# A change to a kernel

A Trainium2 kernel in raw Bass. Each change is traced through the code before it is run; then its result is given, and at the end why.

## The inputs

From the reference program:

~~~python
D_MODEL = 2048
BATCH = 1
SEQ = 256
DEPTH = 1
EPS = 1e-6
Q_BLOCK = 128
NEG = -1e30
MLA_HEADS = 8
MLA_Q_RANK = 512
MLA_KV_RANK = 256
MLA_NOPE = 128
MLA_ROPE = 64
MLA_V = 128
ROPE_THETA = 10000.0
NSA_HEADS = 16
NSA_KV_GROUPS = 2
NSA_HPG = NSA_HEADS // NSA_KV_GROUPS
NSA_DK = 64
NSA_DV = 64
CMP_LEN = 32
CMP_STRIDE = 16
CMP_HIDDEN = 256
SEL_LEN = 64
SEL_TOPK = 16
WINDOW = 512
FORCE_BONUS = 1e4
NSA_KV_WIDTH = NSA_KV_GROUPS * (NSA_DK + NSA_DV)
MIX_WIDTH = MLA_HEADS * MLA_V + NSA_HEADS * NSA_DV
MLP_HIDDEN = 4 * D_MODEL
IN_SIZES = (MLA_Q_RANK, MLA_KV_RANK, MLA_ROPE, NSA_HEADS * NSA_DK,
            NSA_KV_WIDTH, NSA_KV_WIDTH, NSA_KV_WIDTH, 3 * NSA_HEADS)
IN_WIDTH = sum(IN_SIZES)
kernel_name = "hybrid_mla_nsa_block"
_drawn_inputs = setup_inputs
def setup_inputs(seed: int = 0) -> dict:
    key = jax.random.key(seed)
    ks = jax.random.split(key, 24)
    f32 = jnp.float32
    def w(k, shape, fan_in):
        return jax.random.normal(k, shape, f32) * (fan_in ** -0.5)
    def gain(k, shape):
        return 1.0 + 0.02 * jax.random.normal(k, shape, f32)
    L = DEPTH
    return {
        "x": jax.random.normal(ks[0], (BATCH, SEQ, D_MODEL), f32),
        "positions": jnp.broadcast_to(jnp.arange(SEQ, dtype=jnp.int32), (BATCH, SEQ)),
        "attn_norm_w": gain(ks[1], (L, D_MODEL)),
        "w_in": w(ks[2], (L, D_MODEL, IN_WIDTH), D_MODEL),
        "mla_q_norm_w": gain(ks[3], (L, MLA_Q_RANK)),
        "mla_w_uq": w(ks[4], (L, MLA_Q_RANK, MLA_HEADS * (MLA_NOPE + MLA_ROPE)), MLA_Q_RANK),
        "mla_kv_norm_w": gain(ks[5], (L, MLA_KV_RANK)),
        "mla_w_ukv": w(ks[6], (L, MLA_KV_RANK, MLA_HEADS * (MLA_NOPE + MLA_V)), MLA_KV_RANK),
        "cmp_pos_k": 0.1 * jax.random.normal(ks[7], (L, CMP_LEN, NSA_DK), f32),
        "cmp_pos_v": 0.1 * jax.random.normal(ks[8], (L, CMP_LEN, NSA_DV), f32),
        "cmp_w1_k": w(ks[9], (L, CMP_LEN * NSA_DK, CMP_HIDDEN), CMP_LEN * NSA_DK),
        "cmp_w2_k": w(ks[10], (L, CMP_HIDDEN, NSA_DK), CMP_HIDDEN),
        "cmp_w1_v": w(ks[11], (L, CMP_LEN * NSA_DV, CMP_HIDDEN), CMP_LEN * NSA_DV),
        "cmp_w2_v": w(ks[12], (L, CMP_HIDDEN, NSA_DV), CMP_HIDDEN),
        "mla_out_norm_w": gain(ks[13], (L, MLA_HEADS * MLA_V)),
        "nsa_out_norm_w": gain(ks[14], (L, NSA_HEADS * NSA_DV)),
        "w_o": w(ks[15], (L, MIX_WIDTH, D_MODEL), MIX_WIDTH),
        "mlp_norm_w": gain(ks[16], (L, D_MODEL)),
        "w_up": w(ks[17], (L, D_MODEL, MLP_HIDDEN), D_MODEL),
        "w_down": w(ks[18], (L, MLP_HIDDEN, D_MODEL), MLP_HIDDEN),
        "final_norm_w": gain(ks[19], (D_MODEL,)),
    }
def setup_inputs(seed=0):
    import zlib
    import numpy as np
    out = dict(_drawn_inputs(seed))
    spreads = {}
    factors = {'mla_q_norm_w': 5.986,
     'mla_kv_norm_w': 3.747,
     'cmp_pos_k': 8.0,
     'mla_out_norm_w': 5.162,
     'nsa_out_norm_w': 5.519,
     'mlp_norm_w': 3.818,
     'final_norm_w': 2.929}
    for name, (base, spread) in spreads.items():
        noise = np.random.default_rng([zlib.crc32(name.encode()), seed]).standard_normal(out[name].shape)
        drawn = base * np.exp(spread * noise) if base else spread * noise
        out[name] = __import__('jax').numpy.asarray(drawn.astype(out[name].dtype))
    for name, factor in factors.items():
        out[name] = (out[name] * factor).astype(out[name].dtype)
    return out
~~~

## The kernel

This version passes the check below. Parts that the changes do not touch are left out, as marked.

~~~python
from contextlib import ExitStack
import numpy as np
import concourse.bass as bass
from concourse import mybir
F32 = mybir.dt.float32
F32R = mybir.dt.float32r
I32 = mybir.dt.int32
ALU = mybir.AluOpType
ACT = mybir.ActivationFunctionType
AX = mybir.AxisListType
P = 128
T, D = 256, 2048
TT = T // P
KT = D // P
EPS = 1e-6
QR, KVR, NOPE, ROPE, MH, MV = 512, 256, 128, 64, 8, 128
NH, NG, DK = 16, 2, 64
CMP_LEN, CMP_STRIDE, CMP_HID = 32, 16, 256
NC = (T - CMP_LEN) // CMP_STRIDE + 1
# ... lines 20 to 41 left out
CMP = (21, 23, 25, 27)
A_IN = (22, 24, 26, 28, 29, 30, 31, 32)
RAW, SPLIT = 4, 2
G = 8
# ... lines 46 to 109 left out
def build(nc, a, out):
    with ExitStack() as ctx:
        def seq(base, *specs):
            made = []
            for name, shape, dt in specs:
                made.append(nc.alloc_sbuf_tensor_at(name, shape, dt, offset=base))
                base += (4 * int(np.prod(shape[1:])) + 31) // 32 * 32
            return (*made, base)
# ... lines 118 to 120 left out
        w_hi, w_lo, raw, F_AT = seq(W_AT, ("w_hi", [P, SPLIT, 2048], F32R), ("w_lo", [P, SPLIT, 2048], F32R),
# ... lines 122 to 141 left out
        s_sum = s_both[:, :, :, 1, :]
# ... lines 143 to 156 left out
        ident, wcols, ones, r1, r1q, rc, rm, rn, ssq, root_w, A_AT = seq(
# ... lines 158 to 177 left out
        k2l, qpe, C_END = seq(L_AT, ("k2l", [P, 4, T], F32R), ("qpe", [P, TT, MH * ROPE], F32))
# ... lines 179 to 181 left out
        qpr, v_sb, Q_AT = seq(C_END, ("qpr", [P, TT, MH * ROPE], F32), ("v_sb", [P, TT, MH * MV], F32))
        assert Q2_END <= C_END + 4 * TT * MH * ROPE
        qh, knT, kpT, kpe, R_AT = seq(
            Q_AT, ("qh", [P, MH, T], F32R), ("knT", [P, MH, T], F32), ("kpT", [P, T], F32R), ("kpe", [P, TT, 2 * ROPE], F32))
        knL, e = seq(Q_AT + 4 * MH * T, ("knL", [P, MH, T], F32R))
# ... lines 187 to 192 left out
        assert e == R_AT
        di, prm0, _ = seq(L_AT, ("di", [P, SEEN], I32), ("prm0", [KT, P], F32))
# ... lines 195 to 208 stand in the diff
        flat = ps[:, :, :].rearrange("p b n -> p (b n)")
        def bank(b, n=512, p0=0, p1=P):
            return ps[p0:p1, b, 0:n]
        def pairs(ap):
            return ap.rearrange("p (k t) -> p k t", k=2)
        def sems(*names):
            return [ctx.enter_context(nc.semaphore(n)) for n in names]
        x_in = sems("x_in0", "x_in1", "x_in2", "x_in3")
        x_first, = sems("x_first")
        raw_in = sems(*[f"raw_in{n}" for n in range(RAW)])
        prm0_in, prm_in, cst_in, w2_in, h_in, fw_in, stored = sems("prm0_in", "prm_in", "cst_in", "w2_in", "h_in", "fw_in", "stored")
        hi_done, half_hi, lo_done, w_used, w_half = sems("hi_done", "half_hi", "lo_done", "w_used", "w_half")
        first_done, head_in, head_hi, head_lo = sems("first_done", "head_in", "head_hi", "head_lo")
        next_in, = sems("next_in")
        act_free, dve_free = sems("act_free", "dve_free")
# ... lines 224 to 227 left out
        c_norm, kpe_ok, qpe_out, qpr_ok, qn_out, kn_out, v_out = sems(
            "c_norm", "kpe_ok", "qpe_out", "qpr_ok", "qn_out", "kn_out", "v_out")
        kv_t, kv_out, qp_t, qp_out, blk_f, blk_hi, blk_ok = sems(
            "kv_t", "kv_out", "qp_t", "qp_out", "blk_f", "blk_hi", "blk_ok")
        v_zero, v_pad, half_ok = sems("v_zero", "v_pad", "half_ok")
        vc_hi, vc_ok = sems("vc_hi", "vc_ok")
        half_lo, = sems("half_lo")
        g_low, g_sum, v_rest = sems("g_low", "g_sum", "v_rest")
        qn_lo, kh_ok, kn_lo, kp_lo, qs_hi, qs_lo = sems("qn_lo", "kh_ok", "kn_lo", "kp_lo", "qs_hi", "qs_lo")
        kd_ok, gexp, gate_ok, q_in, q_hi, q_lo, k_hi, rbc_ok, rr_t, rr_ok = sems(
            "kd_ok", "gexp", "gate_ok", "q_in", "q_hi", "q_lo", "k_hi", "rbc_ok", "rr_t", "rr_ok")
        g_sq, g_in, g_th, g_ok, g_t, g_turned, k_t, k_ok = sems(
            "g_sq", "g_in", "g_th", "g_ok", "g_t", "g_turned", "k_t", "k_ok")
        cs_t, cs_in, cs_sub, cs_exp, pc_ok, cb_ok = sems("cs_t", "cs_in", "cs_sub", "cs_exp", "pc_ok", "cb_ok")
        bias_ok, score_t, score_m, exp_ok, prob_ok, pt_t, pt_out, o_t = sems(
# ... lines 243 to 256 stand in the diff
        win = a["w_in"][0].rearrange("(k p) n -> p k n", p=P)
        uq = a["mla_w_uq"][0].rearrange("(k p) (h e) -> p k h e", p=P, e=NOPE + ROPE)
# ... lines 259 to 262 left out
        dn = a["w_down"][0].rearrange("(g k p) n -> p g k n", p=P, g=G)
# ... lines 264 to 290 left out
        def columns(c, half):
            n = int(np.prod(chunk(c)[1]))
            return (0, n) if half is None else (half * n // 2, (half + 1) * n // 2)
        LOOP0 = MLP0 + 8
        assert raw_slot(LOOP0) == 0 and split_slot(LOOP0) == 0
        def loads(c):
            return sum(len(chunk(k)[0]) for k in range(c % RAW, c + 1, RAW))
        def up_at(g, i):
            return 2 * (8 * g - 8 + i)
# ... lines 300 to 306 stand in the diff
            return 2 * (2 + 8 * (g - 1) + 2 * p + 2 if g else 1 + p // 2)
        def spent(n):
            return LOOP0 + n + 1
        x_rows = a["x"][0].rearrange("(t p) d -> t p d", p=P)
        o_rows = out[0].rearrange("(t p) d -> t p d", p=P)
        block = ctx.enter_context(nc.Block())
        TABLE = [(a[name][0].rearrange("(r p) -> r p", p=P), row, n) for name, row, n in (
# ... lines 314 to 318 left out
        def _(sp):
            sp.dma_start(prm0[:, :], a["attn_norm_w"][0].rearrange("(r p) -> r p", p=P)).then_inc(prm0_in, 16)
# ... lines 321 to 324 left out
            for c in range(LOOP0):
# ... lines 326 to 328 left out
                dst = raw[:, raw_slot(c), 0:b * w].rearrange("p (b w) -> p b w", b=b)
# ... lines 330 to 340 left out
                if c == RAW - 1:
                    for src, row, n in TABLE:
                        sp.dma_start(prm[row - KT:row - KT + n, :], src).then_inc(prm_in, 16)
                    sp.dma_start(posi[:, :], a["positions"].rearrange("b (t p) -> p (b t)", p=P),
                                  allow_slow_non_contiguous=True).then_inc(cst_in, 16)
                    sp.dma_start(invf[:, :], a["inv_freq"].rearrange("(o d) -> o d", o=1).broadcast_to((P, HALF))).then_inc(cst_in, 16)
                    for twice in range(2):
                        sp.dma_start(w2k[:, :, twice, :], a["cmp_w2_k"][0].rearrange("(k p) n -> p k n", p=P)).then_inc(w2_in, 16)
                    sp.dma_start(w2v[:, :, :], a["cmp_w2_v"][0].rearrange("(k p) n -> p k n", p=P)).then_inc(w2_in, 16)
                if c == WO_M + 4:
                    sp.wait_ge(y_lo, MH)
                    for t in range(TT):
                        sp.dma_start(h_sb[:, t, :], x_rows[t]).then_inc(h_in, 16)
            def place_free(n):
                if n < RAW:
# ... lines 356 to 361 stand in the diff
                sp.dma_start(dst, dn[:, g, k:k + 2, 1024 * half:1024 * half + 1024]).then_inc(raw_in[n % RAW], 16)
            for g in range(1, G):
                for i in range(8):
# ... lines 365 to 386 stand in the diff
                sp.dma_start(o_rows[1][:, part], h_sb[:, 1, part]).then_inc(stored, 16)
            sp.wait_ge(stored, 16 * 6)
        @block.gpsimd
        def _(pool):
            chain = [0]
            def link(ins):
                chain[0] += 1
                ins.then_inc(pool_c, 1)
                pool.wait_ge(pool_c, chain[0])
            link(pool.memset(ident[:, :], 0.0))
            link(pool.affine_select(out=ident[:, :], in_=ident[:, :], compare_op=ALU.not_equal, fill=1.0, base=0,
# ... lines 398 to 443 left out
            for i, off in enumerate((0, 128, 64, 192, 256, 384, 512, 640)):
                src = kv_sb[:, :, off:off + DK].unsqueeze(2).broadcast_to((P, TT, 2, DK))
# ... lines 446 to 467 left out
            for i in range(len(STEPS) + LAG + 1):
# ... lines 469 to 476 left out
                if i == NMLA:
                    pool.wait_ge(w_used, WO_M)
# ... lines 479 to 488 left out
                for u in range(15):
                    if LASTSTEP[u] + LAG + 1 == i:
# ... lines 491 to 496 stand in the diff
                pool.tensor_tensor(h_sb[:, t, 0:1024], h_sb[:, t, 0:1024], fw[:, 0:1024], ALU.mult).then_inc(weighted, 1)
        def queries(part):
            high = (q2a, q2b)[part // 2][:, :, 2 * (part % 2):2 * (part % 2) + 2, :]
            return high, qfa[:, :, :] if part < 2 else qfb[:, part % 2, :, :]
        def sums_ready(eng, t, group, last):
            if t == 0:
                eng.wait_ge(first_done, group + 1)
            else:
                eng.wait_ge(w_used, last + 1)
        @block.scalar
        def _(act):
# ... lines 508 to 510 left out
            act.activation(sink[:, 0:1], ones[:, :], ACT.Copy).then_inc(warm, 1)
# ... lines 512 to 559 left out
            for t in range(TT):
# ... lines 561 to 563 left out
                for i, (lo, hi) in enumerate(((0, QR), (QR, QR + KVR))):
                    act.wait_ge(ssq_ok, n)
                    n += 1
                    act.activation(sink[:, lo:hi], c_sb[:, t, lo:hi], ACT.Square,
                                   accum_out=ssq[:, 2 + 2 * i + t:3 + 2 * i + t]).then_inc(ssq_ok, 1)
# ... lines 569 to 589 left out
            for i, b0 in ((0, 2), (1, 4)):
# ... lines 591 to 594 left out
                if i:
                    for j in range(2):
                        act.wait_ge(kv_t, 1 + j)
                        src = pairs(bank(6 + j))
# ... lines 599 to 616 left out
            def slot(i):
# ... lines 618 to 634 left out
                for n in range(SOFT[i - 1], SOFT[i - 1] + both) if both else ():
# ... lines 636 to 638 left out
                    act.activation(p[:, P:SEEN], p[:, P:SEEN], ACT.Exp, scale=-1.0, bias=nmax[:, n, 1:2],
                                   accum_out=den[:, n, 1:2]).then_inc(exp_ok, 1)
# ... lines 641 to 645 left out
            for kind, i in PLAN:
# ... lines 647 to 685 left out
                elif kind == "c":
                    act.wait_ge(q_in, i + 1)
                    high, full = queries(i)
                    for e in range(2):
                        r = slice(64 * e, 64 * e + 64)
                        act.activation(high[r, e, :, :], full[r, :, :], ACT.Copy).then_inc(q_hi, 1)
            def turned_hi(k):
                act.wait_ge(ht_t, k + 1)
                act.activation(xT[:, 0, k, :], bank(4 + k % 4, T), ACT.Copy,
# ... lines 695 to 699 left out
            def weights_hi(n, g, i, c0, done):
                act.wait_ge(raw_in[n % RAW], landed(n))
                if n < RAW:
                    act.wait_ge(w_used, LOOP0 - 1 + n % 2)
                act.activation(high4[:, n % RAW, c0:2048], raw[:, n % RAW, c0:2048], ACT.Copy).then_inc(done, 1)
# ... lines 705 to 717 stand in the diff
                act.wait_ge(ready, count)
                act.activation(hid[:, blocks, :], hid[:, blocks, :], ACT.Relu).then_inc(hid_ok, 1)
                act.wait_ge(hid_ok, 2 * n - 1)
                act.activation(hid[:, blocks, :], hid[:, blocks, :], ACT.Square).then_inc(hid_ok, 1)
            def first_copy(half):
                act.wait_ge(w_used, MLP0 + 4 + 4 * half)
                b = 4 * half
                act.activation(hid[:, b:b + 4, :], ps[:, b:b + 4, 0:T], ACT.Copy).then_inc(up_half, 1)
            def up_copy(g, i):
                act.wait_ge(w_used, spent(up_at(g, i)))
# ... lines 728 to 733 stand in the diff
                act.activation(hidT[:, 2 * p:2 * p + 2, :, 0, :].rearrange("p k t n -> p (k t) n"),
                               hid[:, 2 * p:2 * p + 2, :].rearrange("p k (t n) -> p (k t) n", t=TT), ACT.Copy).then_inc(hd_hi, 1)
            def tile_sums_hi(g, p):
                act.wait_ge(s_ok, 3 * (4 * g + p + 1))
                act.activation(s_part[:, p, :, 0, :], s_sum[:, p, :, :], ACT.Copy).then_inc(s_hi, 1)
            for c in range(MLP0 + 1, LOOP0):
# ... lines 740 to 743 left out
                if c in (MLP0 + 3, MLP0 + 4):
                    t = c - MLP0 - 3
                    act.wait_ge(ssq_ok, 6 + t)
                    act.activation(sink2[:, :], h_sb[:, t, :], ACT.Square, accum_out=ssq[:, 10 + t:11 + t]).then_inc(ssq_ok, 1)
                if c == MLP0 + 5:
                    first_copy(0)
                if c == MLP0 + 6:
                    square_relu(slice(0, 4), 1, first_sum, 1)
# ... lines 752 to 756 left out
            sums_hi(1, 0)
            down_weights_hi(1, 0)
            first_copy(1)
            up_weights_hi(1, 1)
            square_relu(slice(4, 8), 2, first_sum, 2)
# ... lines 762 to 767 stand in the diff
                        up_weights_hi(g, i + 1)
                    elif g < G - 1:
# ... lines 770 to 785 left out
                    elif g < G - 1:
                        down_weights_hi(g + 1, 0)
# ... lines 788 to 801 stand in the diff
                down_weights_hi(G, j)
            for t in range(TT):
                act.wait_ge(added, t + 1)
                square_sum(t, 0, 1024, 12 + 2 * t, t)
            def square_root(t, last, before):
                act.wait_ge(fsq, before)
                act.wait_ge(rest_ok, t + 1)
                act.activation(rm[:, t:t + 1], ssq[:, last:last + 1], ACT.Sqrt, scale=1.0 / D, bias=ssq[:, 12 + 2 * t:13 + 2 * t])\
# ... lines 810 to 814 left out
            act.wait_ge(weighted, 1)
# ... lines 816 to 831 left out
        def _(dve):
            chain = [0]
            def link(ins):
                chain[0] += 1
                ins.then_inc(dve_c, 1)
                dve.wait_ge(dve_c, chain[0])
# ... lines 838 to 938 left out
            for y in range(2):
                for g in range(NG):
                    for half in range(2):
                        src = kcT[:, 2 * y + g, 16 * half:16 * half + 16 * NC].rearrange("p (n k two) -> p k n two", n=NC, two=2)[:, :, :, 0]
# ... lines 943 to 1027 left out
            def mean_square(part, dst):
                dve.wait_ge(ysum_t, part + 1)
                square = ssq[:, 6 + 2 * part:8 + 2 * part]
                sums = ps[:, 7, 256:258] if part else ps[:, 5, 0:TT]
# ... lines 1032 to 1142 left out
            def up_weights_lo(g, i):
                n = up_at(g, i)
                dve.wait_ge(up_hi, 8 * (g - 1) + i + 1)
# ... lines 1146 to 1170 stand in the diff
                dve.wait_ge(hid_ok, hidden_blocks(g, p))
            def hidden_lo(g, p):
                dve.wait_ge(hd_hi, 4 * g + p + 1)
                high, rest = [hidT[:, 2 * p:2 * p + 2, :, part, :].rearrange("p k t n -> p (k t) n") for part in range(2)]
                low(rest, hid[:, 2 * p:2 * p + 2, :].rearrange("p k (t n) -> p (k t) n", t=TT), high).then_inc(hd_lo, 1)
            def hidden_parts(g, p):
                q = 3 * (4 * g + p)
                hidden_ready(g, p)
# ... lines 1179 to 1194 stand in the diff
            def first_add(half):
                dve.wait_ge(up_half, half + 1)
                b, o = 4 * half, hid[:, 4 * half:4 * half + 4, :]
                dve.tensor_tensor(o, ps[:, b:b + 4, T:2 * T], o, ALU.add).then_inc(first_sum, 1)
# ... lines 1199 to 1219 stand in the diff
                    for k in range(4 * (c - MLP0) + 4, 4 * (c - MLP0) + 8):
# ... lines 1221 to 1227 left out
            link(dve.tensor_scalar(r1q[:, :], ssq[:, 10:12], 1.0 / D, EPS, ALU.mult, ALU.add))
            link(dve.reciprocal(r1[:, :], r1q[:, :]))
            weight_sums(1, 0)
# ... lines 1231 to 1233 left out
            weight_sums_lo(1, 0)
            first_add(1)
            down_weights_lo(1, 0)
# ... lines 1237 to 1244 stand in the diff
                        up_weights_lo(g, i + 1)
                    elif g < G - 1:
                        up_weights_lo(g + 1, 0)
                    else:
# ... lines 1249 to 1270 stand in the diff
                        down_weights_lo(G, 1)
                    if i >= 5 and g < G - 1:
                        tile_sums_lo(g, i - 5)
            def last_down():
                for t in range(TT):
                    sums_ready(dve, t, 7, LOOP0 + down_at(G, 3))
# ... lines 1277 to 1303 stand in the diff
            def last_add(t, c0, c1):
                o = h_sb[:, t, c0:c1]
                b0 = 2048 + 1024 * t - 1024
                dve.scalar_tensor_tensor(out=o, in0=flat[:, b0 + c0:b0 + c1], scalar=r1[:, t:t + 1], in1=o,
                                         op0=ALU.mult, op1=ALU.add).then_inc(last_in, 1)
            def root(t, part, rest, before, done):
                y, w, minus, half = rc[:, t:t + 1], rc[:, 2 + t:3 + t], root_w[:, t:t + 1], root_w[:, 2 + t:3 + t]
                link(dve.tensor_scalar(half, rest, -0.5, None, ALU.mult))
                dve.wait_ge(fsq, before)
                link(dve.scalar_tensor_tensor(out=minus, in0=part, scalar=-0.5 / D, in1=half, op0=ALU.mult, op1=ALU.add))
# ... lines 1314 to 1316 left out
                dve.scalar_tensor_tensor(out=y, in0=w, scalar=1.5, in1=y, op0=ALU.add, op1=ALU.mult).then_inc(done, 1)
            def last_norm(t, c0, c1):
                o = h_sb[:, t, c0:c1]
                dve.scalar_tensor_tensor(out=o, in0=o, scalar=rc[:, t:t + 1], in1=fw[:, c0:c1],
                                         op0=ALU.mult, op1=ALU.mult).then_inc(normed1, 1)
            dve.wait_ge(first_done, 9)
# ... lines 1323 to 1329 stand in the diff
            root(0, ssq[:, 13:14], ssq[:, 12:13], 3, root0)
            dve.wait_ge(last_t, 1)
# ... lines 1332 to 1338 stand in the diff
            dve.wait_ge(last_t, 3)
            dve.wait_ge(last_in, 3)
            o = h_sb[:, 1, 1792:D]
            dve.scalar_tensor_tensor(out=o, in0=bank(0, 256), scalar=r1[:, 1:2], in1=o, op0=ALU.mult, op1=ALU.add).then_inc(last_in, 1)
            dve.wait_ge(fsq, 4)
            link(dve.scalar_tensor_tensor(out=ssq[:, 14:15], in0=ssq[:, 15:16], scalar=1.0 / D, in1=ssq[:, 14:15],
                                          op0=ALU.mult, op1=ALU.add))
            dve.wait_ge(fsq, 5)
            dve.scalar_tensor_tensor(out=ssq[:, 14:15], in0=ssq[:, 10:11], scalar=1.0 / D, in1=ssq[:, 14:15],
# ... lines 1348 to 1354 left out
        def _(pe):
            def products(slot, shape, stationary, base, start, stop, free=None, only=None, freed=False, by_tile=False, second=None):
                blocks, width = shape
                cols = [(n, min(width, n + 512)) for n in range(0, width, 512)]
                for outer in range(TT if by_tile else blocks):
                    for inner in range(blocks if by_tile else TT):
# ... lines 1361 to 1367 left out
                        first, last = start and b == 0, stop and b == blocks - 1
# ... lines 1369 to 1578 left out
            def slot(i):
# ... lines 1580 to 1596 left out
                if 0 <= j < len(STEPS):
# ... lines 1598 to 1608 left out
                    else:
                        o = bank(7, T)
                        if kind == "mla":
                            first, last = True, True
                            v = [v_sb[:, t, MV * h:MV * h + MV] for t in range(TT)]
                        else:
# ... lines 1615 to 1618 left out
                            first, last = branch == 0 and e == 0, False
# ... lines 1620 to 1623 left out
            def q_products(c, only):
                part, half, s = A_IN.index(c) // 2, A_IN.index(c) % 2, split_slot(c)
# ... lines 1626 to 1643 left out
            for kind, i in PLAN:
# ... lines 1645 to 1652 left out
                elif kind == "w":
                    if i == CMP[0]:
                        pe.wait_ge(blk_ok, 1)
                    y, half, s = CMP.index(i) // 2, CMP.index(i) % 2, split_slot(i)
# ... lines 1657 to 1765 left out
            def up_block(g, i):
                n, q = up_at(g, i), 8 * (g - 1) + i
                s = n % RAW
# ... lines 1769 to 1775 left out
                              start=k == 0, stop=False)
                pe.wait_ge(up_lo, q + 1)
# ... lines 1778 to 1785 stand in the diff
                def tile_sum(part, j):
                    return s_part[:, p, j - 1, part, :]
                def block(part, at):
                    return (high4, low4)[part][:, w, 512 * at:512 * at + 512]
# ... lines 1790 to 1831 stand in the diff
                                c0 = base + 1024 * t + 512 * c
                                v = slice(1024 * b + 512 * c, 1024 * b + 512 * c + 512)
                                pe.matmul(flat[:, c0:c0 + 512], of_hidden(part, 2 * p + b, t), high4[:, w, v],
                                          start=start and b == 0 and part == 0, stop=False)
                    pe.wait_ge(dn_lo, 8 * (g - 1) + i + 1)
                    for b in range(2):
                        for c in range(2):
                            c0 = base + 1024 * t + 512 * c
# ... lines 1840 to 1861 stand in the diff
                    k = 2 * (j - 4) + b
                    o = bank(0, width) if apart else flat[:, HIGH[t] + n0:HIGH[t] + n0 + width]
                    w = slice(1024 * b + n0, 1024 * b + n0 + width)
# ... lines 1865 to 1868 left out
            for j in (6, 7):
                pe.wait_ge(dn_lo, 8 * (G - 1) + j + 1)
                for n0 in (0, 512):
                    m = last_block(0, j, n0)
            m.then_inc(first_done, 1)
            pe.wait_ge(added, 2)
# ... lines 1875 to 1895 left out
~~~

## The check

Each version is built for the chip and then run in the instruction-level simulator with its race detector on. The run must end, and the outputs must be finite and agree with the reference within bounds. A version can fail by a data race, a semaphore race, a deadlock, NaN or inf, wrong values, a read of memory that it has not written, or a refusal by the build. The simulator fills memory that was never written with NaN and refuses most reads of bytes that still belong to an earlier tile. The race detector takes semaphore waits and drains, with what follows from them, as order. Queue order serves between TensorE's matmuls and transposes, except in the row-tile case below; on another engine it does not order a compute instruction's write after an earlier compute instruction's read, whatever the distance. It also counts as data races, when nothing orders them, two engines on one PSUM bank and 32-partition quadrant, reads included; two matmuls from different row tiles of one tiling mode into one bank and quadrant; and two Pool instructions in which different Q7 cores both read or both write the same 16 partitions, the cores being counted from each operand's start partition. A wait on an engine's compute instruction covers its earlier compute instructions. Most reads of SBUF or PSUM bytes last written under another tensor's name are refused, padding included.

## Change 1, to the kernel above

~~~diff
--- before.py
+++ after.py
@@ -195,14 +195,18 @@
         x_sb, _ = seq(C_END, ("x_sb", [P, TT, D], F32))
         h_sb, e = seq(Q_AT, ("h_sb", [P, TT, D], F32))
         assert e <= R_AT
-        sink2, e = seq(C_END, ("sink2", [P, D], F32))
+        sink2, e = seq(A_AT + 3 * P + 4 * 3 * 2048, ("sink2", [P, D], F32))
         assert e <= Q_AT
-        hid, acc, T_AT = seq(A_AT, ("hid", [P, 8, T], F32), ("acc", [P, TT, 1024], F32))
+        T_AT = A_AT + 3 * P
         t_low, t_high, e = seq(T_AT, ("t_low", [P, 2, 2048], F32R), ("t_high", [P, 2, 2048], F32R))
+        t_sum, e = seq(T_AT, ("t_sum", [P, 2, 2048], F32))
+        sink3, e = seq(T_AT, ("sink3", [P, 1024], F32))
+        whole, e = seq(T_AT, ("whole", [P, 2, 7, 512], F32))
+        hid, acc, e = seq(T_AT + 4 * 4 * 2048, ("hid", [P, 8, T], F32), ("acc", [P, 1024], F32))
         assert e <= Q_AT
-        t_sum, e = seq(T_AT, ("t_sum", [P, 2, 2048], F32))
-        acc7, e = seq(Q_AT + 4 * TT * D, ("acc7", [P, 7, 512], F32))
+        stage, e = seq(Q_AT + 4 * TT * D, ("stage", [P, 7, 512], F32))
         assert e <= nc.sbuf_usable_end
+        sums = nc.dram_tensor("product_sums", (P, 2, 7, 512), F32, kind="Internal").ap()
         fw, e = seq(X_AT, ("fw", [P, D], F32))
         assert e <= Y_AT
         ps = ctx.enter_context(nc.psum_tensor("ps", [P, 8, 512], F32))
@@ -243,14 +247,15 @@
             "bias_ok", "score_t", "score_m", "exp_ok", "prob_ok", "pt_t", "pt_out", "o_t")
         y_out, y_sq, y_hi, y_lo, sq_sum, ysum_t, ysum_ok, yr_ok, guessed = sems(
             "y_out", "y_sq", "y_hi", "y_lo", "sq_sum", "ysum_t", "ysum_ok", "yr_ok", "guessed")
-        merged, added, weighted, normed0, normed1, fsq, root_ok = sems(
-            "merged", "added", "weighted", "normed0", "normed1", "fsq", "root_ok")
+        merged, added, weighted, normed0, normed1, fsq = sems(
+            "merged", "added", "weighted", "normed0", "normed1", "fsq")
         ht_t, ht_hi, ht_lo, hd_hi, hd_lo = sems("ht_t", "ht_hi", "ht_lo", "hd_hi", "hd_lo")
         up_hi, up_lo, dn_hi, dn_lo, sum_ok, sum_hi, sum_lo = sems(
             "up_hi", "up_lo", "dn_hi", "dn_lo", "sum_ok", "sum_hi", "sum_lo")
         first_sum, up_half, up_sum, hid_ok, s_ok, s_hi, s_lo = sems(
             "first_sum", "up_half", "up_sum", "hid_ok", "s_ok", "s_hi", "s_lo")
-        prod_out, half_t, half_out = sems("prod_out", "half_t", "half_out")
+        sum_in, sum_both = sems("sum_in", "sum_both")
+        prod_out, stage_in, back = sems("prod_out", "stage_in", "back")
         last_t, last_in, weighted0, root0, root1 = sems("last_t", "last_in", "weighted0", "root0", "root1")
         sin_table, = sems("sin_table")
         rest_ok, sqrt_ok, sqrt_table, root_n = sems("rest_ok", "sqrt_ok", "sqrt_table", "root_n")
@@ -300,7 +305,7 @@
         def down_at(g, i):
             return up_at(g, i) + 1 if g < G else up_at(G, 0) + i
         def quad(n):
-            return n % 2 == 1 and n < up_at(G, 0) and n // 2 % 8 < 4
+            return n % 2 == 1 and n < up_at(G, 0)
         def landed(n):
             return 16 * (loads(LOOP0 - RAW + n % RAW) + sum(2 if quad(m) else 1 for m in range(n % RAW, n + 1, RAW)))
         def hidden_blocks(g, p):
@@ -356,6 +361,17 @@
                     sp.wait_ge(lo_done, LOOP0 + n - RAW + 1)
                 else:
                     sp.wait_ge(w_used, spent(n - RAW))
+            def load_quad(g, i):
+                n, s, half, k = down_at(g, i), 8 * (g - 1) + i, i // 4, 2 * (i % 4)
+                place_free(n)
+                if s:
+                    sp.wait_ge(sum_in, 32 * s)
+                left, right = [slice(1024 * half + 512 * c, 1024 * half + 512 * c + 512) for c in range(2)]
+                for b, (row, cols) in enumerate(((k, left), (k + 1, right))):
+                    sp.dma_start(t_sum[:, s % 2, 512 * b:512 * b + 512], dn[:, g - 1, row, cols]).then_inc(sum_in, 16)
+                dst = raw[:, n % RAW, :].rearrange("p (b n) -> p b n", b=4)
+                sp.dma_start(dst[:, 1:3, :], dn[:, g - 1, k:k + 2, left]).then_inc(raw_in[n % RAW], 16)
+                sp.dma_start(dst[:, 3, :], dn[:, g - 1, k + 1, right]).then_inc(raw_in[n % RAW], 16)
             def load_down(n, g, k, half):
                 place_free(n)
                 dst = raw[:, n % RAW, :].rearrange("p (a n) -> p a n", a=2)
@@ -365,22 +381,22 @@
                     n = up_at(g, i)
                     place_free(n)
                     sp.dma_start(raw[:, n % RAW, :].rearrange("p (k n) -> p k n", k=KT), upb[:, :, g, i, :]).then_inc(raw_in[n % RAW], 16)
-                    n = down_at(g, i)
-                    if i < 4:
-                        place_free(n)
-                        dst = raw[:, n % RAW, :].rearrange("p (b n) -> p b n", b=4)
-                        for half, into in enumerate((dst[:, 1:3, :], dst[:, 0:4:3, :])):
-                            sp.dma_start(into, dn[:, g - 1, 2 * i:2 * i + 2, 512 * half:512 * half + 512]).then_inc(raw_in[n % RAW], 16)
-                    else:
-                        load_down(n, g - 1, 2 * (i - 4), 1)
+                    load_quad(g, i)
             for j in range(8):
+                if j == 4:
+                    for half in range(2):
+                        sp.wait_ge(stage_in, 32 * (2 * G - 3 + half))
+                        if half:
+                            sp.wait_ge(back, 16)
+                        sp.wait_ge(w_used, spent(down_at(G - 1, 7)))
+                        sp.dma_start(whole[:, half, :, :], sums[:, half, :, :]).then_inc(back, 16)
                 load_down(down_at(G, j), G - 1, 2 * (j % 4), j // 4)
             sp.wait_ge(w_used, spent(up_at(G - 1, 7)))
             sp.dma_start(fw[:, :], a["final_norm_w"].rearrange("(o d) -> o d", o=1).broadcast_to((P, D))).then_inc(fw_in, 16)
             sp.wait_ge(normed0, 1)
             sp.dma_start(o_rows[0][:, 0:1024], h_sb[:, 0, 0:1024]).then_inc(stored, 16)
             sp.wait_ge(normed1, 1)
-            sp.dma_start(o_rows[0][:, 1024:D], acc[:, 0, :]).then_inc(stored, 16)
+            sp.dma_start(o_rows[0][:, 1024:D], acc[:, :]).then_inc(stored, 16)
             for q, (done, count) in enumerate(((normed1, 2), (normed0, 2), (normed1, 3))):
                 sp.wait_ge(done, count)
                 part = (slice(1024, 1280), slice(0, 512), slice(1280, D))[q]
@@ -491,6 +507,33 @@
                         sum_squares(u)
                 if i == LASTSTEP[MH] + LAG + 2:
                     root_of_sums(0, rm[:, :])
+            def add_block(g, i):
+                n, s, half, k = down_at(g, i), 8 * (g - 1) + i, i // 4, 2 * (i % 4)
+                pool.wait_ge(sum_in, 32 * (s + 1))
+                if s:
+                    pool.wait_ge(sum_both, 32 * s)
+                src = dn[:, g - 1, k, 1024 * half + 512:1024 * half + 1024]
+                for b in range(2):
+                    pool.dma_start(t_sum[:, s % 2, 512 * b:512 * b + 512], src, accum_op=ALU.add).then_inc(sum_both, 16)
+            def add_products(g, half):
+                pool.wait_ge(prod_out, 7 * (2 * (g - 1) + half + 1))
+                for banks in (slice(0, 4), slice(4, 7)):
+                    if g == 1:
+                        pool.dma_start(sums[:, half, banks, :], stage[:, banks, :]).then_inc(stage_in, 16)
+                    else:
+                        pool.dma_start(sums[:, half, banks, :], stage[:, banks, :], accum_op=ALU.add).then_inc(stage_in, 16)
+            add_block(1, 0)
+            for g in range(1, G):
+                for i in range(8):
+                    if i == 0 and g > 1:
+                        add_products(g - 1, 1)
+                    if i == 4:
+                        add_products(g, 0)
+                    if i < 7:
+                        add_block(g, i + 1)
+                    elif g < G - 1:
+                        add_block(g + 1, 0)
+            add_products(G - 1, 1)
             pool.wait_ge(fw_in, 16)
             for t in range(TT):
                 pool.wait_ge(fsq, t + 1)
@@ -705,13 +748,16 @@
             def up_weights_hi(g, i):
                 weights_hi(up_at(g, i), g, i, 0, up_hi)
             def down_weights_hi(g, i):
-                weights_hi(down_at(g, i), g, i, 512 if g < G and i < 4 else 0, dn_hi)
-            def sums_hi(g, p):
-                s = 4 * (g - 1) + p
+                weights_hi(down_at(g, i), g, i, 512 if g < G else 0, dn_hi)
+            def sums_hi(g, i):
+                s = 8 * (g - 1) + i
                 for half in range(2):
-                    act.wait_ge(sum_ok, 3 * s + (3 if half else 1))
+                    if half:
+                        act.wait_ge(sum_ok, 2 * s + 2)
+                    else:
+                        act.wait_ge(sum_both, 32 * (s + 1))
                     if half == 0 and s >= 2:
-                        act.wait_ge(w_used, spent(down_at((s - 2) // 4 + 1, (s - 2) % 4)))
+                        act.wait_ge(w_used, spent(2 * s - 3))
                     c = slice(1024 * half, 1024 * half + 1024)
                     act.activation(t_high[:, s % 2, c], t_sum[:, s % 2, c], ACT.Copy).then_inc(sum_hi, 1)
             def square_relu(blocks, n, ready, count):
@@ -728,6 +774,13 @@
                 act.wait_ge(hd_lo, 4 * (g - 1) + i // 2 + 1)
                 act.wait_ge(s_ok, 3 * (4 * (g - 1) + i // 2 + 1))
                 act.activation(hid[:, i, :], bank(0, T), ACT.Copy).then_inc(up_half, 1)
+            def products_out(g, half):
+                m = 2 * (g - 1) + half
+                act.wait_ge(w_used, spent(down_at(g, 4 * half + 3)))
+                if m:
+                    act.wait_ge(stage_in, 32 * m)
+                for b in range(1, 8):
+                    act.activation(stage[:, b - 1, :], bank(b), ACT.Copy).then_inc(prod_out, 1)
             def hidden_hi(g, p):
                 act.wait_ge(hid_ok, hidden_blocks(g, p))
                 act.wait_ge(w_used, spent(down_at(g, 4 + p)) if g else MLP0)
@@ -762,6 +815,10 @@
             hidden_hi(0, 2)
             for g in range(1, G):
                 for i in range(8):
+                    if i == 0 and g > 1:
+                        products_out(g - 1, 1)
+                    if i == 4:
+                        products_out(g, 0)
                     if (g, i) == (1, 0):
                         up_copy(1, 0)
                     elif i < 7:
@@ -788,14 +845,15 @@
                     else:
                         down_weights_hi(G, 1)
                     square_relu(slice(i, i + 1), 3 + 8 * (g - 1) + i, up_sum, 8 * (g - 1) + i + 1)
-                    if i < 3:
+                    if i < 7:
                         sums_hi(g, i + 1)
-                    elif i == 7 and g < G - 1:
+                    elif g < G - 1:
                         sums_hi(g + 1, 0)
             def square_sum(t, c0, c1, into, n):
                 if n:
                     act.wait_ge(fsq, n)
-                act.activation(sink2[:, 0:c1 - c0], h_sb[:, t, c0:c1], ACT.Square, accum_out=ssq[:, into:into + 1]).then_inc(fsq, 1)
+                act.activation(sink3[:, 0:c1 - c0], h_sb[:, t, c0:c1], ACT.Square, accum_out=ssq[:, into:into + 1]).then_inc(fsq, 1)
+            products_out(G - 1, 1)
             down_weights_hi(G, 2)
             hidden_hi(G - 1, 3)
             for j in range(3, 8):
@@ -1146,25 +1204,22 @@
                 low(low4[:, n % RAW, :], raw[:, n % RAW, :], high4[:, n % RAW, :]).then_inc(up_lo, 1)
             def down_weights_lo(g, i):
                 n = down_at(g, i)
-                c0 = 512 if g < G and i < 4 else 0
+                c0 = 512 if g < G else 0
                 if c0:
-                    dve.wait_ge(sum_ok, 3 * (4 * (g - 1) + i + 1))
+                    dve.wait_ge(sum_ok, 2 * (8 * (g - 1) + i + 1))
                 dve.wait_ge(dn_hi, 8 * (g - 1) + i + 1)
                 low(low4[:, n % RAW, c0:2048], raw[:, n % RAW, c0:2048], high4[:, n % RAW, c0:2048]).then_inc(dn_lo, 1)
-            def weight_sums(g, p):
-                n, s = down_at(g, p), 4 * (g - 1) + p
+            def weight_sums(g, i):
+                n, s = down_at(g, i), 8 * (g - 1) + i
                 dve.wait_ge(raw_in[n % RAW], landed(n))
-                if s >= 2:
-                    dve.wait_ge(w_used, spent(down_at((s - 2) // 4 + 1, (s - 2) % 4)))
+                dve.wait_ge(sum_both, 32 * (s + 1))
                 r = raw[:, n % RAW, :].rearrange("p (b n) -> p b n", b=4)
                 o = t_sum[:, s % 2, :].rearrange("p (b n) -> p b n", b=4)
-                dve.tensor_tensor(o[:, 0:2, :], r[:, 0:1, :].broadcast_to((P, 2, 512)), r[:, 1:4:2, :], ALU.subtract).then_inc(sum_ok, 1)
-                dve.wait_ge(sum_ok, 3 * s + 1)
-                dve.tensor_tensor(o[:, 2, :], r[:, 3, :], o[:, 0, :], ALU.subtract).then_inc(sum_ok, 1)
-                dve.wait_ge(sum_ok, 3 * s + 2)
-                dve.tensor_tensor(o[:, 3, :], o[:, 2, :], r[:, 2, :], ALU.subtract).then_inc(sum_ok, 1)
-            def weight_sums_lo(g, p):
-                s = 4 * (g - 1) + p
+                dve.tensor_tensor(o[:, 2, :], o[:, 0, :], r[:, 3, :], ALU.add).then_inc(sum_ok, 1)
+                dve.wait_ge(sum_ok, 2 * s + 1)
+                dve.tensor_tensor(o[:, 3, :], o[:, 2, :], r[:, 2, :], ALU.add).then_inc(sum_ok, 1)
+            def weight_sums_lo(g, i):
+                s = 8 * (g - 1) + i
                 dve.wait_ge(sum_hi, 2 * s + 2)
                 low(t_low[:, s % 2, :], t_sum[:, s % 2, :], t_high[:, s % 2, :]).then_inc(sum_lo, 1)
             def hidden_ready(g, p):
@@ -1179,16 +1234,16 @@
                 if g < G - 1:
                     dve.wait_ge(w_used, spent(down_at(g, 4 + p)) if g else MLP0)
                     a11, a12 = [hid[:, 2 * p + j, 0:P] for j in range(2)]
-                    a21, a22 = [hid[:, 2 * p + j, P:T] for j in range(2)]
-                    s1, s2, s3, s4 = [s_sum[:, p, j, :] for j in range(4)]
-                    dve.tensor_tensor(s3, a21, a11, ALU.subtract).then_inc(s_ok, 1)
-                    dve.tensor_tensor(s1, a21, a22, ALU.add)
+                    near = hid[:, 2 * p:2 * p + 2, :].rearrange("p k (t n) -> p (k t) n", t=TT)[:, 0:4:3, :]
+                    s3, s1, s2, s4 = [s_sum[:, p, j, :] for j in range(4)]
+                    dve.tensor_tensor(s_sum[:, p, 0:2, :], hid[:, 2 * p:2 * p + 1, P:T].broadcast_to((P, 2, P)), near, ALU.subtract)\
+                        .then_inc(s_ok, 1)
                     dve.wait_ge(s_ok, q + 1)
-                    dve.tensor_tensor(s2, s3, a22, ALU.add).then_inc(s_ok, 1)
+                    dve.tensor_tensor(s2, s1, a11, ALU.subtract).then_inc(s_ok, 1)
                 hidden_lo(g, p)
                 if g < G - 1:
                     dve.wait_ge(s_ok, q + 2)
-                    dve.tensor_tensor(s4, a12, s2, ALU.subtract).then_inc(s_ok, 1)
+                    dve.tensor_tensor(s4, a12, s2, ALU.add).then_inc(s_ok, 1)
             def tile_sums_lo(g, p):
                 dve.wait_ge(s_hi, 4 * g + p + 1)
                 low(s_part[:, p, :, 1, :], s_sum[:, p, :, :], s_part[:, p, :, 0, :]).then_inc(s_lo, 1)
@@ -1199,21 +1254,6 @@
             def up_add(g, i):
                 dve.wait_ge(up_half, 2 + 8 * (g - 1) + i + 1)
                 dve.tensor_tensor(hid[:, i, :], ps[:, 0, T:2 * T], hid[:, i, :], ALU.add).then_inc(up_sum, 1)
-            def products_out(g, banks):
-                dve.wait_ge(w_used, spent(down_at(g, 3)))
-                for b in banks:
-                    o = acc7[:, b - 1, :]
-                    m = dve.tensor_copy(o, bank(b)) if g == 1 else dve.tensor_tensor(o, bank(b), o, ALU.add)
-                    m.then_inc(prod_out, 1)
-            def half_add(g):
-                for t in range(TT):
-                    if t == 0:
-                        dve.wait_ge(half_t, g)
-                    else:
-                        dve.wait_ge(w_used, spent(down_at(g, 7)))
-                    o, src = acc[:, t, :], flat[:, 2048 + 1024 * t:3072 + 1024 * t]
-                    m = dve.tensor_copy(o, src) if g == 1 else dve.tensor_tensor(o, src, o, ALU.add)
-                    m.then_inc(half_out, 1)
             for c in range(MLP0 + 1, LOOP0):
                 split_lo(c)
                 if c <= MLP0 + 2:
@@ -1237,8 +1277,6 @@
             hidden_parts(0, 2)
             for g in range(1, G):
                 for i in range(8):
-                    if i == 4:
-                        products_out(g, (4, 5, 6, 7))
                     if i == 1:
                         hidden_parts(g - 1, 3)
                     if i < 7:
@@ -1249,22 +1287,17 @@
                         down_weights_lo(G, 0)
                     if i == 1:
                         tile_sums_lo(g - 1, 3)
-                    if i == 4:
-                        products_out(g, (1, 2, 3))
                     if i >= 5:
                         hidden_parts(g, i - 5)
                     up_add(g, i)
                     if i == 0 and g == 1:
                         tile_sums_lo(0, 2)
-                    if i < 3:
+                    if i < 7:
                         weight_sums(g, i + 1)
                         down_weights_lo(g, i + 1)
                         weight_sums_lo(g, i + 1)
-                    elif i < 7:
-                        down_weights_lo(g, i + 1)
                     elif g < G - 1:
                         weight_sums(g + 1, 0)
-                        half_add(g)
                         down_weights_lo(g + 1, 0)
                         weight_sums_lo(g + 1, 0)
                     else:
@@ -1277,27 +1310,27 @@
                     o = h_sb[:, t, 0:1024]
                     dve.scalar_tensor_tensor(out=o, in0=flat[:, 1024 * t:1024 * t + 1024], scalar=r1[:, t:t + 1], in1=o,
                                              op0=ALU.mult, op1=ALU.add).then_inc(added, 1)
-            def combine(dst, x, y, op):
-                link(dve.tensor_tensor(acc7[:, dst, :], acc7[:, x, :], acc7[:, y, :], op))
-            def merge(t, c0, c1, src):
-                o = h_sb[:, t, c0:c1]
-                dve.scalar_tensor_tensor(out=o, in0=src, scalar=r1[:, t:t + 1], in1=o, op0=ALU.mult, op1=ALU.add).then_inc(merged, 1)
-            half_add(G - 1)
+            def combine(half, dst, x, y, op):
+                w = whole[:, half, :, :]
+                link(dve.tensor_tensor(w[:, dst, :], w[:, x, :], w[:, y, :], op))
+            def merge(half):
+                dve.wait_ge(back, 16 * (half + 1))
+                for dst, x, y, op in ((1, 0, 1, ALU.add), (0, 0, 5, ALU.add), (6, 6, 0, ALU.subtract), (0, 4, 0, ALU.subtract),
+                                      (2, 0, 2, ALU.add), (3, 3, 6, ALU.subtract), (6, 6, 4, ALU.add)):
+                    combine(half, dst, x, y, op)
+                for n, q in enumerate((1, 2, 3, 6)):
+                    t, c0 = n // 2, 1024 * half + 512 * (n % 2)
+                    o = h_sb[:, t, c0:c0 + 512]
+                    dve.scalar_tensor_tensor(out=o, in0=whole[:, half, q, :], scalar=r1[:, t:t + 1], in1=o, op0=ALU.mult, op1=ALU.add)\
+                        .then_inc(merged, 1)
             hidden_parts(G - 1, 3)
-            down_weights_lo(G, 2)
-            for n, (dst, x, y, op) in enumerate(((1, 0, 1, ALU.add), (0, 0, 5, ALU.add), (6, 0, 6, ALU.add), (0, 0, 4, ALU.add),
-                                                 (2, 0, 2, ALU.add), (3, 6, 3, ALU.subtract), (6, 6, 4, ALU.add))):
-                combine(dst, x, y, op)
-                if n == 3:
-                    down_weights_lo(G, 3)
-            for n, q in enumerate((1, 2, 3, 6)):
-                merge(n // 2, 512 * (n % 2), 512 * (n % 2) + 512, acc7[:, q, :])
-            dve.wait_ge(half_out, 2 * (G - 1))
-            for t in range(TT):
-                merge(t, 1024, D, acc[:, t, :])
-            for j in range(4, 6):
+            for j in range(2, 4):
                 down_weights_lo(G, j)
-            dve.wait_ge(merged, 6)
+            merge(0)
+            down_weights_lo(G, 4)
+            merge(1)
+            down_weights_lo(G, 5)
+            dve.wait_ge(merged, 8)
             last_down()
             for j in range(6, 8):
                 down_weights_lo(G, j)
@@ -1323,7 +1356,7 @@
             last_add(0, 1024, D)
             dve.wait_ge(fw_in, 16)
             dve.wait_ge(last_in, 1)
-            dve.tensor_tensor(acc[:, 0, :], h_sb[:, 0, 1024:D], fw[:, 1024:D], ALU.mult).then_inc(weighted0, 1)
+            dve.tensor_tensor(acc[:, :], h_sb[:, 0, 1024:D], fw[:, 1024:D], ALU.mult).then_inc(weighted0, 1)
             dve.wait_ge(fsq, 2)
             dve.tensor_scalar(ssq[:, 12:13], ssq[:, 12:13], 1.0 / D, EPS, ALU.mult, ALU.add).then_inc(rest_ok, 1)
             dve.wait_ge(rest_ok, 1)
@@ -1332,7 +1365,7 @@
             last_add(1, 1024, 1536)
             dve.wait_ge(root0, 1)
             dve.wait_ge(weighted0, 1)
-            dve.tensor_scalar(acc[:, 0, :], acc[:, 0, :], rc[:, 0:1], None, ALU.mult).then_inc(normed1, 1)
+            dve.tensor_scalar(acc[:, :], acc[:, :], rc[:, 0:1], None, ALU.mult).then_inc(normed1, 1)
             link(dve.tensor_scalar(ssq[:, 14:15], ssq[:, 14:15], 1.0 / D, EPS, ALU.mult, ALU.add))
             dve.wait_ge(last_t, 2)
             last_add(1, 1536, D)
@@ -1778,8 +1811,9 @@
                 for k in range(KT):
                     m = pe.matmul(bank(0, T), low4[:, s, P * k:P * k + P], xT[:, 0, k, :], start=False, stop=k == KT - 1)
                 m.then_inc(w_used, 1)
-            def down_quad(g, p):
-                n, s = down_at(g, p), 4 * (g - 1) + p
+            def down_quad(g, i):
+                n, s, p = down_at(g, i), 8 * (g - 1) + i, i % 4
+                m = 2 * (g - 1) + i // 4
                 w = n % RAW
                 def tile(part, j, t):
                     return hidT[:, 2 * p + j, t, part, :]
@@ -1790,42 +1824,40 @@
                 def block_sum(part, at):
                     return (t_high, t_low)[part][:, s % 2, 512 * at:512 * at + 512]
                 left = {1: lambda part: tile(part, 0, 0), 2: lambda part: tile(part, 1, 0), 3: lambda part: tile_sum(part, 4),
-                        4: lambda part: tile(part, 1, 1), 5: lambda part: tile_sum(part, 1), 6: lambda part: tile_sum(part, 2),
-                        7: lambda part: tile_sum(part, 3)}
+                        4: lambda part: tile(part, 1, 1), 5: lambda part: tile_sum(part, 2), 6: lambda part: tile_sum(part, 3),
+                        7: lambda part: tile_sum(part, 1)}
                 right = {1: lambda part: block(part, 1), 2: lambda part: block(part, 2), 3: lambda part: block(part, 3),
                          4: lambda part: block_sum(part, 3), 5: lambda part: block_sum(part, 0),
                          6: lambda part: block_sum(part, 2), 7: lambda part: block_sum(part, 1)}
                 pe.wait_ge(hd_lo, 4 * (g - 1) + p + 1)
                 pe.wait_ge(s_lo, 4 * (g - 1) + p + 1)
-                pe.wait_ge(dn_hi, 8 * (g - 1) + p + 1)
+                pe.wait_ge(dn_hi, s + 1)
                 for b in (1, 2, 3, 5, 7, 6, 4):
-                    if b == 1 and p == 0 and g > 1:
-                        pe.wait_ge(prod_out, 7 * (g - 1))
+                    if b == 1 and p == 0 and m:
+                        pe.wait_ge(prod_out, 7 * m)
                     if b == 5:
                         pe.wait_ge(sum_hi, 2 * s + 2)
-                        if p == 0 and g == 1:
+                        if s == 0:
                             pe.wait_ge(first_sum, 2)
-                        elif p == 0:
-                            pe.wait_ge(half_out, 2 * (g - 1))
                     pe.matmul(bank(b), left[b](0), right[b](0), start=p == 0, stop=False)
                     pe.matmul(bank(b), left[b](1), right[b](0), start=False, stop=False)
                 for b in (1, 2, 3, 5, 7, 6, 4):
                     if b == 1:
-                        pe.wait_ge(dn_lo, 8 * (g - 1) + p + 1)
+                        pe.wait_ge(dn_lo, s + 1)
                     if b == 5:
                         pe.wait_ge(sum_lo, s + 1)
-                    m = pe.matmul(bank(b), left[b](0), right[b](1), start=False, stop=p == 3)
-                m.then_inc(w_used, 1)
-            def down_half(g, i, base, start, stop, done):
-                n, p = down_at(g, i), i % 4
+                    last = pe.matmul(bank(b), left[b](0), right[b](1), start=False, stop=p == 3)
+                last.then_inc(w_used, 1)
+            def down_half(i, base, start, stop):
+                g, n, p = G, down_at(G, i), i % 4
                 w = n % RAW
                 pe.wait_ge(hd_lo, 4 * (g - 1) + p + 1)
                 pe.wait_ge(dn_hi, 8 * (g - 1) + i + 1)
                 for t in range(TT):
-                    if start and g < G:
-                        pe.wait_ge(prod_out, 7 * (g - 1) + 2 + 2 * t)
-                    if start and g == G and i == 4:
-                        pe.wait_ge(half_out, 2 * (G - 2) + t + 1)
+                    if start and i == 0:
+                        pe.wait_ge(prod_out, 7 * (2 * G - 3) + 1 + 2 * t)
+                    if start and i == 4:
+                        pe.wait_ge(prod_out, 7 * (2 * G - 2))
                     for part in range(2):
                         for b in range(2):
                             for c in range(2):
@@ -1840,22 +1872,18 @@
                             v = slice(1024 * b + 512 * c, 1024 * b + 512 * c + 512)
                             m = pe.matmul(flat[:, c0:c0 + 512], of_hidden(0, 2 * p + b, t), low4[:, w, v], start=False, stop=stop and b == 1)
                     if stop and t == 0:
-                        m.then_inc(done, 1)
+                        m.then_inc(first_done, 1)
                 m.then_inc(w_used, 1)
             for g in range(1, G):
                 for i in range(8):
                     up_block(g, i)
-                    if i < 4:
-                        down_quad(g, i)
-                    else:
-                        down_half(g, i, 2048, i == 4, i == 7, half_t)
+                    down_quad(g, i)
             for j in range(4):
                 if j == 0:
                     pe.wait_ge(up_sum, 8 * (G - 1))
-                    pe.wait_ge(prod_out, 7 * (G - 1))
-                down_half(G, j, 0, j == 0, j == 3, first_done)
+                down_half(j, 0, j == 0, j == 3)
             for j in range(4, 6):
-                down_half(G, j, 2048, j == 4, False, first_done)
+                down_half(j, 2048, j == 4, False)
             def last_block(t, j, n0, width=512, apart=False):
                 s = down_at(G, j) % RAW
                 for b in range(2):
~~~

### Trace

1. The diff in order.
   - Layout: `sink2` moves to A_AT+384+24576. `T_AT` becomes A_AT+384. `t_low`, `t_high`, `t_sum`, `sink3` and `whole` lie there, `hid` and a halved `acc` at T_AT+32768. `acc7` becomes `stage`, and DRAM `product_sums` is new.
   - Semaphores: `root_ok`, `half_t`, `half_out` go; `sum_in`, `sum_both`, `stage_in`, `back` come.
   - `quad(n)`: all odd n below `up_at(G, 0)`.
   - SP: `load_quad`; two `whole` loads at j == 4; `acc` store.
   - Pool: accumulating DMAs `add_block`, `add_products`.
   - ACT: `sums_hi` per i, `products_out`, `sink3`.
   - DVE: new `weight_sums`, tile sums with new signs, `merge` by half; `products_out` and `half_add` go.
   - PE: eight quads per group, `down_half` only for G.

2. Layout in bytes. `t_low` is T+0..16384 and `t_high` T+16384..32768. `t_sum` is T+0..16384, so `low(t_low, t_sum, t_high)` works in place, as before. `sink2` is T+24576..32768, which is `t_high` slot 1. `hid` follows at T+32768..40960 and `acc` ends at T+45056. From A_AT that is 45440, where the old end was 49152, so `assert e <= Q_AT` holds more easily. `whole` takes 28672 bytes and stays below `hid`.

3. Is the algebra still right? `near` picks (k t) indices 0 and 3: a11 and a22. So s3 = a21−a11, s1 = a21−a22, s2 = s1−a11, s4 = a12+s2, stored at indices 0, 1, 2, 3. `tile_sum(part, j)` reads j−1, giving bank 5 s1, 6 s2, 7 s3, 3 s4. Weights: raw blocks 1, 2, 3 are b11, b21, b22; t0 = b11+b12, t1 = b22+b12, t2 = t0+b22, t3 = t2+b21.
   - P1 = a11·b11, P2 = a12·b21, P3 = s4·b22, P4 = a22·t3, P5 = s1·t0, P6 = s2·t2, P7 = s3·t1.

4. `combine` by hand. w1 = P1+P2, the top left output. w0 = P1+P6 = (a21−a22)t2 − a11(b12+b22). w6 = P7−w0 = −a21·b11 + a22·t2. w0 = P5−w0 = −(a21−a22)b22 + a11(b12+b22). w2 = w0+P3 = a11·b12 + a12·b22. w3 = P4−w6 = a21·b11 + a22·b21. w6+P5 = a21·b12 + a22·b22. All four are right, and `merge` sends q = 1, 2, 3, 6 to (t0,left), (t0,right), (t1,left), (t1,right).

5. `t_sum` slot reuse: can the SP DMA for s overwrite bytes PE still reads as `t_low`? `place_free(n)` with n = 2s+1 waits `spent(n - RAW)`, which is quad s−2. At s = 2, n = 5, it waits for n = 1. That quad waited `sum_hi` and `sum_lo`, so ACT and DVE have finished too. The removed DVE `w_used` wait is replaced through `sum_both` ← `sum_in` ← this wait. Covered. For s = 0 and 1, `place_free` waits `lo_done` LOOP0−2 and LOOP0, far into the MLP; what earlier lay there is in left-out lines.

6. The accumulate DMAs read their destination, and the Trainium skill (DMA: Bandwidth & Descriptors) says the earlier DMA's semaphore must be waited for. `add_block` waits `sum_in` 32(s+1), both plain loads, before adding into two disjoint blocks. SP issues load s only after `sum_in` 32s and Pool issues adds s only after `sum_both` 32s, so no count mixes rounds.

7. `product_sums`: Pool never waits `stage_in`. Does g = 2 half 0 add onto data still in flight? `add_products(2, 0)` needs `prod_out` 21. ACT produces counts 15..21 only after `stage_in` 64, both g = 1 stores complete. The same wait protects `stage` from overwrite. g == 1 writes each half plainly first, so no unwritten DRAM is accumulated. m = 13 needs `stage_in` 416. Ordered throughout.

8. PSUM. PE with p == 0 and m > 0 waits `prod_out` 7m before bank 1, so all seven banks were copied; bank 0 belongs to `up_block`. At s == 0 the `first_sum` 2 wait remains before banks 5, 7, 6, 4. For G: 7·13+1 = 92 means bank 1 copied (banks 0–1 are t = 0), 94 covers bank 3, and 98 covers 4–7; bank 0 has `up_sum` 56. The G copies run in order 1..7 on ACT, each incrementing on its own completion.

9. Deadlock? PE quad (g,3) needs `add_block(g, 3)`, issued in Pool's i = 2 trip, before `add_products(g, 0)` at i = 4. ACT's `sums_hi(g, 4)` at the end of i = 3 needs `add_block(g, 4)`, Pool's i = 3, and quad (g,2). ACT `products_out(g, 0)` needs quad (g,3) alone plus an older `stage_in`. At the turn, `add_block(g+1, 0)` precedes the half 1 add. At the end SP blocks before loading j = 4 on `stage_in` 416 and 448; 448 needs ACT `products_out(G - 1, 1)`, which stands before `down_weights_hi(G, 2)`, and chunks j = 0..3 are already requested. DVE does `down_weights_lo` 2 and 3 before `merge(0)`. No cycle.

10. Raw counts: each quad gives two `raw_in` increments, and `landed` counts 2 for n up to 111; chunks 112..119 count 1. `raw` block 0 is never loaded, but ACT and DVE start at column 512 and PE uses blocks 1, 2, 3. `down_weights_lo` overwrites after `sum_ok` 2(s+1), both DVE reads done.

11. Tile sums: `s_ok` gets q+1, q+2, q+3, each dependent read behind its wait; the double-width first operation writes both s3 and s1. Reuse waits `spent(down_at(g, 4 + p))`, the second of the two quads that read pair p. `hidden_hi` waits the same.

12. `whole` over `t_sum`/`t_high`: SP waits `spent(down_at(G - 1, 7))`, the last quad. DVE waits `back` 16 and 32; SP waits 16 before the second load. `sink3` overwrites `whole` only after `added`, which follows `merged` 8 = 4+4. The early `sink2` write of `t_high` slot 1 bytes precedes ACT's own s = 1 write by way of the DVE `r1` computation and `sum_ok`; the exact `ssq_ok` wait is left out.

13. Operands: accumulation is issued from Pool, as the DMA page requires; DMA touches only SBUF and DRAM; ACT reads PSUM into SBUF; DVE takes at most one PSUM input. `first_done` keeps its counts, since only G's half with `stop` increments it.

14. Weighing: nothing met so far fails. The riskiest new access is the accumulate into `sums`, closed by `act.wait_ge(stage_in, 32 * m)` through `prod_out`. The residue is the older use of the moved regions, in lines left out. The forecast is a pass.

Verdict before the run: it passes the check (chance of passing: 80 in 100).

### Result

The version passed the check. It also gave the right result on a Trainium2 chip.

## Why change 1 passed

A near version deadlocked:

~~~text
DeadlockException: Deadlock detected!
simulate(): machine quiescent with 37 timeline(s) still parked — deadlock:
  core 0 I-1064: parked on SemWait { wait: SyncWait { sync_type: semaphore, id: 240, ant_name: Some("sum_in"), wait_mode: sem_ge_imm, wait_value: Some(128), wait_reg: None }, receive_overhead_ns: 8 }
  core 0 I-2184: parked on SemWait { wait: SyncWait { sync_type: semaphore, id: 230, ant_name: Some("sum_ok"), wait_mode: sem_ge_imm, wait_value: Some(4), wait_reg: None }, receive_overhead_ns: 8 }
[cut]
~~~

From that version to this one:

~~~diff
--- before.py
+++ after.py
@@ -1294,10 +1294,10 @@
                         tile_sums_lo(0, 2)
                     if i < 7:
+                        weight_sums(g, i + 1)
                         down_weights_lo(g, i + 1)
-                        weight_sums(g, i + 1)
                         weight_sums_lo(g, i + 1)
                     elif g < G - 1:
+                        weight_sums(g + 1, 0)
                         down_weights_lo(g + 1, 0)
-                        weight_sums(g + 1, 0)
                         weight_sums_lo(g + 1, 0)
                     else:
~~~

The two versions differ only in the order of two calls on DVE's queue. `down_weights_lo(g, i)` waits `sum_ok` 2·(8(g−1)+i+1). The only printed increments of `sum_ok` are the two in `weight_sums`, also on DVE. DVE issues in order, so `weight_sums(g, i + 1)` has to stand first, and here it does.

The near version swaps them. `weight_sums(1, 0)`, before the loop, brings `sum_ok` to 2. At the end of trip (1, 0), `down_weights_lo(1, 1)` waits for 4 and blocks the queue that holds `weight_sums(1, 1)`. The message's `sum_ok` 4 fits this wait. It also fits ACT's `sums_hi(1, 1)`, which waits 2·1+2; the message does not name the engine, but either wait lacks the increments of `weight_sums(1, 1)`, which stands behind the blocked DVE wait.

The parked `sum_in` 128 is likely Pool's `add_block(1, 3)`. SP's load for s = 3 needs `spent(3)`, quad s = 1, which never finishes without its `dn_lo`, so `sum_in` stays at 96.

The rule is from the code: a wait cannot be met by increments queued behind it on the same engine. The turn `weight_sums(g + 1, 0)`, then `down_weights_lo(g + 1, 0)`, follows it too. A chip hang of the near version is not run; the passing version ran correctly on a chip.

The trace in hindsight. The forecast was right. Steps 6 to 9 decided it, closing the accumulate, PSUM and cross-engine orders. Step 9's deadlock check never tested DVE's `weight_sums` before `down_weights_lo`; step 10 used `sum_ok` 2(s+1) only against overwriting, so the near fault's place went unexamined.

Step 10 is false in "`landed` counts 2 for n up to 111": only odd n below 112 are quads; even n count 1. Step 13 is false in "only G's half with `stop` increments it": `m.then_inc(first_done, 1)` after the `last_block` loop does so too.

Steps 5 and 12 rested on left-out lines. The pass settles, for the check, their doubts about older data in the moved regions.

To carry over. When a change makes one engine wait on a semaphore that only the same engine increments, check for every trip and turn that the incrementing call is issued before the wait, and count both values.
